# Merging the expert weight streams into larger DMAs and regrouping their arrival semaphores

A Trainium2 kernel in raw Bass, reviewed for correctness before it was run.

## The reference

~~~python
import jax
import jax.numpy as jnp
from jax import lax
import numpy as np
D_MODEL = 1024
BATCH = 1
SEQ = 256
DEPTH = 1
CHUNK = 64
D_MIX = D_MODEL
D_CONV = D_MIX // 2
D_LRU = D_MIX - D_CONV
CONV_GROUPS = 8
LRU_HEADS = 8
LRU_HEAD_DIM = D_LRU // LRU_HEADS
SHORT_CONV_WIDTH = 3
LRU_CONV_WIDTH = 4
LRU_C = 8.0
IN_COLS = 3 * D_CONV + 2 * D_LRU
N_EXPERTS = 32
TOP_K = 4
D_EXPERT = D_MODEL
SWIGLU_LIMIT = 7.0
SWIGLU_ALPHA = 1.702
EXPERT_BLOCK = 256
LN_EPS = 1e-5
DEEPNORM_ALPHA = (2.0 * DEPTH) ** 0.25
DEEPNORM_BETA = (8.0 * DEPTH) ** -0.25
kernel_name = "hybrid_conv_rglru_moe_deepnorm"
def _layer_norm(x, g, b):
    xf = x.astype(jnp.float32)
    mu = jnp.mean(xf, axis=-1, keepdims=True)
    var = jnp.mean(jnp.square(xf - mu), axis=-1, keepdims=True)
    return ((xf - mu) * lax.rsqrt(var + LN_EPS) * g.astype(jnp.float32) + b.astype(jnp.float32)).astype(x.dtype)
def _causal_depthwise_conv(u, w):
    k = w.shape[0]
    return lax.conv_general_dilated(
        u, w[:, None, :].astype(u.dtype), window_strides=(1,), padding=[(k - 1, 0)],
        dimension_numbers=('NWC', 'WIO', 'NWC'), feature_group_count=u.shape[-1])
def _linear_recurrence_combine(left, right):
    a_l, b_l = left
    a_r, b_r = right
    return a_l * a_r, a_r * b_l + b_r
def _rg_lru(u, w_r, b_r, w_i, b_i, lam):
    bsz, seq, width = u.shape
    uh = u.reshape(bsz, seq, LRU_HEADS, LRU_HEAD_DIM)
    r = jax.nn.sigmoid((jnp.einsum('bshi,hij->bshj', uh, w_r).reshape(bsz, seq, width) + b_r).astype(jnp.float32))
    i = jax.nn.sigmoid((jnp.einsum('bshi,hij->bshj', uh, w_i).reshape(bsz, seq, width) + b_i).astype(jnp.float32))
    log_a = -LRU_C * r * jax.nn.softplus(-lam.astype(jnp.float32))
    a = jnp.exp(log_a)
    b = jnp.sqrt(-jnp.expm1(2.0 * log_a)) * (i * u.astype(jnp.float32))
    _, h = lax.associative_scan(_linear_recurrence_combine, (a, b), axis=1)
    return h.astype(u.dtype)
def _mixer(x, w_in, conv_w, lru_conv_w, lru_conv_b, w_rgate, b_rgate, w_igate, b_igate, lru_lambda, w_out):
    proj = jnp.einsum('bsd,dc->bsc', x, w_in)
    c_b, c_c, c_h, r_x, r_g = jnp.split(
        proj, [D_CONV, 2 * D_CONV, 3 * D_CONV, 3 * D_CONV + D_LRU], axis=-1)
    y_conv = c_b * _causal_depthwise_conv(c_c * c_h, conv_w)
    u = _causal_depthwise_conv(r_x, lru_conv_w) + lru_conv_b
    y_lru = _rg_lru(u, w_rgate, b_rgate, w_igate, b_igate, lru_lambda) * jax.nn.gelu(r_g)
    mix = jnp.concatenate([y_conv, y_lru], axis=-1)
    return jnp.einsum('bsc,cd->bsd', mix, w_out)
def _moe(x, w_router, b_router, w_gu, b_gu, w_dn, b_dn):
    bsz, seq, d = x.shape
    n_tok = bsz * seq
    n_assign = n_tok * TOP_K
    n_blocks = -(-n_assign // EXPERT_BLOCK) + N_EXPERTS
    xt = x.reshape(n_tok, d)
    logits = (xt @ w_router + b_router).astype(jnp.float32)
    top_v, top_e = lax.top_k(logits, TOP_K)
    gates = jax.nn.softmax(top_v, axis=-1).astype(x.dtype)
    flat_e = top_e.reshape(-1)
    order = jnp.argsort(flat_e)
    e_sorted = flat_e[order]
    counts = jnp.bincount(flat_e, length=N_EXPERTS)
    padded = (counts + EXPERT_BLOCK - 1) // EXPERT_BLOCK * EXPERT_BLOCK
    pad_end = jnp.cumsum(padded)
    pad_start = pad_end - padded
    grp_start = jnp.cumsum(counts) - counts
    dest = pad_start[e_sorted] + jnp.arange(n_assign) - grp_start[e_sorted]
    x_pad = jnp.zeros((n_blocks * EXPERT_BLOCK, d), x.dtype).at[dest].set(xt[order // TOP_K])
    block_e = jnp.minimum(
        jnp.searchsorted(pad_end, jnp.arange(n_blocks) * EXPERT_BLOCK, side='right'), N_EXPERTS - 1)
    def expert_block(args):
        xb, e = args
        h = xb @ w_gu[e] + b_gu[e]
        h_glu = jnp.minimum(h[:, :D_EXPERT], SWIGLU_LIMIT)
        h_lin = jnp.clip(h[:, D_EXPERT:], -SWIGLU_LIMIT, SWIGLU_LIMIT)
        act = h_glu * jax.nn.sigmoid(SWIGLU_ALPHA * h_glu) * (h_lin + 1.0)
        return act @ w_dn[e] + b_dn[e]
    y_pad = lax.map(expert_block, (x_pad.reshape(n_blocks, EXPERT_BLOCK, d), block_e))
    y_pad = y_pad.reshape(n_blocks * EXPERT_BLOCK, d)
    slot = jnp.zeros((n_assign,), dest.dtype).at[order].set(dest)
    y = y_pad[slot].reshape(n_tok, TOP_K, d)
    return jnp.einsum('tkd,tk->td', y, gates).reshape(bsz, seq, d)
def setup_inputs(seed: int = 0) -> dict:
    key = jax.random.key(seed)
    ks = jax.random.split(key, 22)
    f32 = jnp.float32
    nrm = lambda k, shape, s: jax.random.normal(k, shape, f32) * s
    u = jax.random.uniform(ks[11], (DEPTH, D_LRU), f32, minval=0.9, maxval=0.999)
    s = u ** (1.0 / LRU_C)
    lru_lambda = jnp.log(s) - jnp.log1p(-s)
    return {
        "x": nrm(ks[0], (BATCH, SEQ, D_MODEL), 1.0),
        "w_in": nrm(ks[1], (DEPTH, D_MODEL, IN_COLS), D_MODEL ** -0.5),
        "conv_w": nrm(ks[2], (DEPTH, SHORT_CONV_WIDTH, D_CONV), SHORT_CONV_WIDTH ** -0.5),
        "lru_conv_w": nrm(ks[3], (DEPTH, LRU_CONV_WIDTH, D_LRU), LRU_CONV_WIDTH ** -0.5),
        "lru_conv_b": nrm(ks[4], (DEPTH, D_LRU), 0.01),
        "w_rgate": nrm(ks[5], (DEPTH, LRU_HEADS, LRU_HEAD_DIM, LRU_HEAD_DIM), LRU_HEAD_DIM ** -0.5),
        "b_rgate": nrm(ks[6], (DEPTH, D_LRU), 0.01),
        "w_igate": nrm(ks[7], (DEPTH, LRU_HEADS, LRU_HEAD_DIM, LRU_HEAD_DIM), LRU_HEAD_DIM ** -0.5),
        "b_igate": nrm(ks[8], (DEPTH, D_LRU), 0.01),
        "lru_lambda": lru_lambda,
        "w_out": nrm(ks[9], (DEPTH, D_MIX, D_MODEL), D_MIX ** -0.5 * DEEPNORM_BETA),
        "ln1_g": 1.0 + nrm(ks[10], (DEPTH, D_MODEL), 0.02),
        "ln1_b": nrm(ks[12], (DEPTH, D_MODEL), 0.02),
        "w_router": nrm(ks[13], (DEPTH, D_MODEL, N_EXPERTS), D_MODEL ** -0.5),
        "b_router": nrm(ks[14], (DEPTH, N_EXPERTS), 0.01),
        "w_gate_up": nrm(ks[15], (DEPTH, N_EXPERTS, D_MODEL, 2 * D_EXPERT), D_MODEL ** -0.5),
        "b_gate_up": nrm(ks[16], (DEPTH, N_EXPERTS, 2 * D_EXPERT), 0.01),
        "w_down": nrm(ks[17], (DEPTH, N_EXPERTS, D_EXPERT, D_MODEL), D_EXPERT ** -0.5 * DEEPNORM_BETA),
        "b_down": nrm(ks[18], (DEPTH, N_EXPERTS, D_MODEL), 0.01),
        "ln2_g": 1.0 + nrm(ks[19], (DEPTH, D_MODEL), 0.02),
        "ln2_b": nrm(ks[20], (DEPTH, D_MODEL), 0.02),
    }
def reference(x, w_in, conv_w, lru_conv_w, lru_conv_b, w_rgate, b_rgate, w_igate, b_igate, lru_lambda,
              w_out, ln1_g, ln1_b, w_router, b_router, w_gate_up, b_gate_up, w_down, b_down, ln2_g, ln2_b):
    for l in range(DEPTH):
        mixed = _mixer(x, w_in[l], conv_w[l], lru_conv_w[l], lru_conv_b[l], w_rgate[l], b_rgate[l],
                       w_igate[l], b_igate[l], lru_lambda[l], w_out[l])
        x = _layer_norm(DEEPNORM_ALPHA * x + mixed, ln1_g[l], ln1_b[l])
        ffn = _moe(x, w_router[l], b_router[l], w_gate_up[l], b_gate_up[l], w_down[l], b_down[l])
        x = _layer_norm(DEEPNORM_ALPHA * x + ffn, ln2_g[l], ln2_b[l])
    return x
_drawn_inputs = setup_inputs
def setup_inputs(seed=0):
    import zlib
    import numpy as np
    out = dict(_drawn_inputs(seed))
    spreads = {}
    factors = {'lru_conv_b': 3.111,
     'b_rgate': 64.0,
     'b_igate': 44.491,
     'b_router': 3.451,
     'b_gate_up': 8.0,
     'b_down': 8.0,
     'ln2_g': 8.054,
     'ln2_b': 8.37}
    for name, (base, spread) in spreads.items():
        noise = np.random.default_rng([zlib.crc32(name.encode()), seed]).standard_normal(out[name].shape)
        drawn = base * np.exp(spread * noise) if base else spread * noise
        out[name] = jnp.asarray(drawn.astype(out[name].dtype))
    for name, factor in factors.items():
        out[name] = (out[name] * factor).astype(out[name].dtype)
    return out
~~~

## The kernel before

This version passed the check below.

Parts that the change does not touch are left out, as marked.

~~~python
from contextlib import ExitStack
import concourse.bass as bass
from concourse import mybir
F32 = mybir.dt.float32
BF16 = mybir.dt.bfloat16
I32 = mybir.dt.int32
U32 = mybir.dt.uint32
ALU = mybir.AluOpType
ACT = mybir.ActivationFunctionType
AX = mybir.AxisListType
P = 128
SLOTS = 32
GROUPS = P // SLOTS
LRU_C = 8.0
SWIGLU_LIMIT = 7.0
SWIGLU_ALPHA = 1.702
LN_EPS = 1e-5
TOP_K = 4
GELU_IN = 2.0 * (2.0 / 3.141592653589793) ** 0.5
GELU_CUBE = 0.044715
TINY = 1e-35
def trunk(nc, x, w_in, conv_w, lru_conv_w, lru_conv_b, w_rgate, b_rgate, w_igate, b_igate, lru_lambda, w_out,
          ln1_g, ln1_b, w_router, b_router, w_gate_up, b_gate_up, w_down, b_down, ln2_g, ln2_b, out):
    SEQ, D = x.shape[1], x.shape[2]
    KT = D // P
    TH = SEQ // P
    C = D // 2
    CT = C // P
    E = w_router.shape[2]
    F = w_down.shape[2]
    HD = w_rgate.shape[2]
    CW = conv_w.shape[1]
    LW = lru_conv_w.shape[1]
    alpha = (2.0 * x.shape[0]) ** 0.25
    assert (SEQ, D, E, F) == (256, 1024, 32, 1024) and 2 * HD == P
    QF = F // GROUPS
    MAXB = TOP_K * SEQ // SLOTS + E
    GC = 4
    DC = 2
    GK = KT // GC
    PIECE = 512
    RX, RG, CC, CH, CB = range(5)
    COLS = {RX: 3 * C, RG: 3 * C + C, CC: C, CH: 2 * C, CB: 0}
    with ExitStack() as ctx:
        def sb(name, shape, dt=F32):
            return ctx.enter_context(nc.sbuf_tensor(name, shape, dt))
        def sem(name):
            return ctx.enter_context(nc.semaphore(name))
        gu_buf = sb("gu_buf", [P, 2, KT, 2 * F])
        dn_buf = sb("dn_buf", [P, KT, D])
        xs = sb("xs", [P, TH, D])
        turned = sb("turned", [P, KT, SEQ])
# ... lines 53 to 56 left out
        stack_ident = sb("stack_ident", [P, E])
        slot_iota = sb("slot_iota", [P, GROUPS, SLOTS])
        before = sb("before", [P, P], BF16)
        ones_bf = sb("ones_bf", [P, P], BF16)
# ... lines 61 to 63 left out
        scaled_ident = sb("scaled_ident", [P, P])
        onehot = sb("onehot", [P, TH, GROUPS, SLOTS])
        gated = sb("gated", [P, TH, P])
        back = sb("back", [P, TH * P])
# ... lines 68 to 71 left out
        act_t = sb("act_t", [P, KT, SLOTS])
        bias_sel = sb("bias_sel", [P, GROUPS, SLOTS])
        places = sb("places", [P, TH, E])
        gates = sb("gates", [P, TH, E])
        small = sb("small", [P, 384])
        bounds = sb("bounds", [1, E + 1], I32)
        expert_of = sb("expert_of", [1, P], I32)
        w_piece = gu_buf[:, 1].rearrange("p (s a) (b n) -> p s (a b) n", s=4, n=PIECE)
        piece_slot = {RX: 0, RG: 1, CC: 2, CH: 3, CB: 0}
        w_out_v = gu_buf[:, 1, 2:6].rearrange("p a (b n) -> p (a b) n", n=D)
        scratch = dn_buf[:].rearrange("p q n -> p (q n)")
        at = [0]
        def take(n):
# ... lines 85 to 101 left out
        gates_t = turned_v[:, 2 * QF:2 * QF + SEQ]
        dn_extra = [late[:, 0, :], late[:, 1, :], mix_v[:, D:2 * D], turned_v[:, D:2 * D]]
        ident_v = ident[:].rearrange("p (j e) -> p j e", j=GROUPS)
        sel_bf = bias_sel[:].rearrange("p j s -> p (j s)")[:, 0:E].bitcast(BF16).rearrange("p (h e) -> p h e", h=TH)
        prm = small[:, 0:64]
        N_PRM = CT * (LW + CW + 4)
        off_lw, off_cw, off_lb, off_br, off_bi, off_lam = [CT * v for v in (0, LW, LW + CW, LW + CW + 1, LW + CW + 2, LW + CW + 3)]
        ps = ctx.enter_context(nc.psum_tensor("ps", [P, 8, 512], F32))
        HB, Y0, Y1, TB = 4, 5, 6, 7
        RB, YB = Y0, Y1
# ... lines 112 to 117 left out
        def like(v, tile):
            return tile.rearrange("p (a n) -> p a n", a=2) if len(v.shape) == 3 else tile
        S = {n: sem(n) for n in (
            "x_in0", "x_in1", "params_in", "matrices_in", "router_in", "wout_in0", "wout_in1", "ln1_in", "ln2_in", "bgu_in", "bdn_in", "extra_in", "stored",
            "ident_ok", "consts", "params_zero", "matrices_zero", "closed_zero",
            "params_ps", "params_ok", "xt_ps", "xt_act", "xt_dve", "proj", "rx_sb", "rg_sb", "cc_sb", "u_ok", "lam_ok", "lam_sig",
# ... lines 124 to 128 left out
            "rows_t_ok", "sel_bias", "h_ps", "onehot_ok", "y_sb", "back_sb", "rows_ps", "gated_ok", "back_ps", "act_ok",
            "act_t_sb", "y_ps", "glu_ok", "lin_ok", "scaled_ok", "sig_ok",
            "acc_done", "fin_var", "fin_centred", "fin_rstd", "fin_ok", "dve_link", "pool_link")}
        w_in_s = [sem(f"w_in{i}") for i in range(5)]
        rx2_in = sem("rx2_in")
        gu_in = [[sem(f"gu_in{b}{c}") for c in range(GC)] for b in range(2)]
        dn_in = [sem(f"dn_in{c}") for c in range(DC)]
        gu_used = [sem(f"gu_used{c}") for c in range(GC - 1)] + [S["h_ps"]]
        dn_used = [sem("dn_used0"), S["y_ps"]]
        gu_src = w_gate_up[0].rearrange("e (p k) n -> e p (k n)", p=P)
        dn_src = w_down[0].rearrange("e (p q) n -> e p (q n)", p=P)
        DK = KT // DC
        GRUN, DRUN = GK * 2 * F, DK * D
        def gu_chunk(b, c):
            return gu_buf[:, b, GK * c:GK * (c + 1), :].rearrange("p k n -> p (k n)")
        def dn_chunk(c):
            return dn_buf[:, DK * c:DK * (c + 1), :].rearrange("p q n -> p (q n)")
        w_in_src = w_in[0].rearrange("(k p) n -> p k n", p=P)
        w_out_src = w_out[0].rearrange("(k p) n -> p k n", p=P)
        x_src = x[0].rearrange("(h p) d -> p h d", p=P)
        out_dst = out[0].rearrange("(h p) d -> p h d", p=P)
        block = ctx.enter_context(nc.Block())
        @block.sync
        def _(sp):
            def load_gu(e, b, c):
                return sp.dma_start(gu_chunk(b, c), gu_src[e][:, GRUN * c:GRUN * (c + 1)]).then_inc(gu_in[b][c], 16)
            def load_dn(e, c):
                return sp.dma_start(dn_chunk(c), dn_src[e][:, DRUN * c:DRUN * (c + 1)]).then_inc(dn_in[c], 16)
            for h in range(TH):
                sp.dma_start(xs[:, h, :], x_src[:, h, :]).then_inc(S[f"x_in{h}"], 16)
            sp.wait_ge(S["params_zero"], 1)
            row = 0
            for src, n in ((lru_conv_w[0].rearrange("k (i p) -> (k i) p", p=P), LW), (conv_w[0].rearrange("k (i p) -> (k i) p", p=P), CW),
                           (lru_conv_b[0].rearrange("(i p) -> i p", p=P), 1), (b_rgate[0].rearrange("(i p) -> i p", p=P), 1),
                           (b_igate[0].rearrange("(i p) -> i p", p=P), 1), (lru_lambda[0].rearrange("(i p) -> i p", p=P), 1)):
                sp.dma_start(params_in[row:row + n * CT, :], src).then_inc(S["params_in"], 16)
                row += n * CT
            half_p = PIECE // 2
            sp.dma_start(w_piece[:, piece_slot[RX], :, 0:half_p], w_in_src[:, :, COLS[RX]:COLS[RX] + half_p]).then_inc(w_in_s[RX], 16)
            sp.dma_start(w_piece[:, piece_slot[RX], :, half_p:], w_in_src[:, :, COLS[RX] + half_p:COLS[RX] + PIECE]).then_inc(rx2_in, 16)
            for i in (RG, CC, CH):
                sp.dma_start(w_piece[:, piece_slot[i]], w_in_src[:, :, COLS[i]:COLS[i] + PIECE]).then_inc(w_in_s[i], 16)
            sp.wait_ge(S["proj"], 1)
            sp.dma_start(w_piece[:, piece_slot[CB]], w_in_src[:, :, COLS[CB]:COLS[CB] + PIECE]).then_inc(w_in_s[CB], 16)
            for c in range(2):
                load_gu(0, 0, c)
            sp.wait_ge(S["proj"], 2)
            sp.dma_start(w_out_v[:, 0:CT], w_out_src[:, CT:KT]).then_inc(S["wout_in0"], 16)
            for c in range(2, GC):
                load_gu(0, 0, c)
            sp.wait_ge(S["gates_ps"], 2)
            sp.dma_start(late[:, 0, :], ln1_g[0:1, :].to_broadcast([P, D])).then_inc(S["ln1_in"], 16)
            sp.dma_start(late[:, 1, :], ln1_b[0:1, :].to_broadcast([P, D])).then_inc(S["ln1_in"], 16)
            sp.wait_ge(S["proj"], 3)
            sp.dma_start(w_out_v[:, CT:KT], w_out_src[:, 0:CT]).then_inc(S["wout_in1"], 16)
            sp.wait_ge(S["proj"], 4)
            load_gu(1, 1, 3)
            sp.wait_ge(S["proj"], 5)
            load_gu(1, 1, 0)
            bias_src = b_gate_up[0].rearrange("e (two j n) -> j e two n", two=2, j=GROUPS)
            for j in range(GROUPS):
                sp.dma_start(b_gu[E * j:E * (j + 1), :].rearrange("p (two n) -> p two n", two=2), bias_src[j]).then_inc(S["bgu_in"], 16)
            def load_extra(j):
                sp.dma_start(dn_extra[j], dn_src[1][:, D * j:D * (j + 1)]).then_inc(S["extra_in"], 16)
            load_extra(3)
            sp.wait_ge(S["mix_lru"], 1)
            sp.wait_ge(S["mix_conv"], 2)
            for c in range(DC):
                load_dn(0, c)
            sp.wait_ge(S["lru_out_ps"], 1)
            load_gu(1, 1, 1)
            sp.wait_ge(S["out_ps"], 2 * TH)
            load_gu(1, 1, 2)
            sp.wait_ge(S["x1_ok"], 2 * TH)
            load_extra(0)
            load_extra(1)
            sp.wait_ge(S["lpart_ps"], 1)
            load_extra(2)
            for j in range(GROUPS):
                sp.dma_start(b_dn[E * j:E * (j + 1), :], b_down[0][:, QF * j:QF * (j + 1)]).then_inc(S["bdn_in"], 16)
            sp.wait_ge(S["bounds_ok"], 1)
            def blocks_before(e):
                return sp.value_load(bounds[0:1, bass.ds(e, 1)], min_val=1, max_val=MAXB)
            def stream_gu(e, b):
                used = blocks_before(e - 1)
                for c in range(GC):
                    sp.wait_ge(gu_used[c], used)
                    sp.dma_start(gu_chunk(b, c),
                                 gu_src[bass.ds(e, 1)].rearrange("o p r -> p (o r)")[:, GRUN * c:GRUN * (c + 1)]).then_inc(gu_in[b][c], 16)
            def stream_dn_chunk(e, c, used):
                sp.wait_ge(dn_used[c], used)
                sp.dma_start(dn_chunk(c), dn_src[bass.ds(e, 1)].rearrange("o p r -> p (o r)")[:, DRUN * c:DRUN * (c + 1)]).then_inc(dn_in[c], 16)
            def stream_dn(e):
                used = blocks_before(e)
                for c in range(DC):
                    stream_dn_chunk(e, c, used)
            stream_gu(2, 0)
            after_0 = blocks_before(1)
            stream_dn_chunk(1, 1, after_0)
            stream_dn_chunk(2, 0, after_0)
            stream_dn_chunk(2, 1, blocks_before(2))
            stream_gu(3, 1)
            with sp.Fori(2, E // 2) as pair:
                stream_dn(pair * 2 - 1)
                stream_gu(pair * 2, 0)
                stream_dn(pair * 2)
                stream_gu(pair * 2 + 1, 1)
            stream_dn(E - 1)
            sp.dma_start(late[:, 0, :], ln2_g[0:1, :].to_broadcast([P, D])).then_inc(S["ln2_in"], 16)
            sp.dma_start(late[:, 1, :], ln2_b[0:1, :].to_broadcast([P, D])).then_inc(S["ln2_in"], 16)
            for h in range(TH):
                for c in range(2):
                    sp.wait_ge(S["fin_ok"], 2 * h + c + 1)
                    sp.dma_start(out_dst[:, h, 512 * c:512 * c + 512], xs[:, h, 512 * c:512 * c + 512]).then_inc(S["stored"], 16)
            sp.wait_ge(S["stored"], 16 * 2 * TH)
        @block.gpsimd
        def _(pool):
            links = [0]
            def link(ins):
                links[0] += 1
                ins.then_inc(S["pool_link"], 1)
                pool.wait_ge(S["pool_link"], links[0])
            nc.gpsimd.memset(params_in, 0.0).then_inc(S["params_zero"], 1)
            link(nc.gpsimd.memset(ident[:], 0.0))
            nc.gpsimd.affine_select(out=ident[:], in_=ident[:], compare_op=ALU.not_equal, fill=1.0, base=0,
                                    pattern=[[-1, P]], channel_multiplier=1).then_inc(S["ident_ok"], 1)
            nc.gpsimd.memset(late[:, 0, 0:CT * P], 0.0).then_inc(S["matrices_zero"], 1)
            nc.gpsimd.memset(late[:, 1, 0:CT * P], 0.0).then_inc(S["matrices_zero"], 1)
            nc.gpsimd.iota(slot_iota[:], pattern=[[0, GROUPS], [1, SLOTS]], base=0, channel_multiplier=0,
                           allow_small_or_imprecise_dtypes=True)
            nc.gpsimd.iota(block_base[:], pattern=[[SLOTS, MAXB + 1]], base=0, channel_multiplier=0,
                           allow_small_or_imprecise_dtypes=True)
            nc.gpsimd.iota(part_iota[:], pattern=[[0, 1]], base=0, channel_multiplier=1,
                           allow_small_or_imprecise_dtypes=True)
            link(nc.gpsimd.memset(gated[:, 0, :], 1.0))
            link(nc.gpsimd.affine_select(out=gated[:, 1, :], in_=gated[:, 0, :], compare_op=ALU.is_gt, fill=0.0, base=0,
                                         pattern=[[1, P]], channel_multiplier=-1))
            nc.gpsimd.tensor_copy(before[:], gated[:, 1, :])
            nc.gpsimd.tensor_copy(ones_bf[:], gated[:, 0, :])
            pool.wait_ge(S["ident_ok"], 1)
            nc.gpsimd.tensor_scalar(scaled_ident[:], ident[:], alpha, None, ALU.mult)
            nc.gpsimd.memset(closed, 0.0).then_inc(S["closed_zero"], 1)
            nc.gpsimd.memset(small[:, 380:382], -0.5).then_inc(S["consts"], 1)
            for h in range(TH):
                pool.wait_ge(S["var_ok"], h + 1)
                nc.gpsimd.tensor_tensor(small[:, 374 + h:375 + h], small[:, 370 + h:371 + h], small[:, 380:381], ALU.pow).then_inc(S["rstd_ok"], 1)
            for h in range(TH):
                pool.wait_ge(S["fin_var"], h + 1)
                nc.gpsimd.tensor_tensor(small[:, 374 + h:375 + h], small[:, 370 + h:371 + h], small[:, 380:381], ALU.pow).then_inc(S["fin_rstd"], 1)
        @block.scalar
        def _(act):
            for b in (0, 2):
                act.wait_ge(S["xt_ps"], b + 1)
                nc.scalar.copy(turned[:, 2 * b:2 * b + 2, :], ps[:, b, :].rearrange("p (k t) -> p k t", k=2)).then_inc(S["xt_act"], 1)
            act.wait_ge(S["matrices_zero"], 2)
            for dst, src in ((wr_bd, w_rgate), (wi_bd, w_igate)):
                heads = src[0].rearrange("(i two) r c -> two r i c", two=2)
                for s in range(2):
                    act.dma_start(dst[HD * s:HD * (s + 1), :, HD * s:HD * (s + 1)], heads[s]).then_inc(S["matrices_in"], 16)
            act.dma_start(wr[:], w_router[0].rearrange("(k p) e -> p k e", p=P)).then_inc(S["router_in"], 16)
            act.dma_start(b_rout[:], b_router[0:1, :].to_broadcast([P, E])).then_inc(S["router_in"], 16)
            act.wait_ge(S["lam_ok"], 1)
            nc.scalar.activation(small[:, 80:84], small[:, 76:80], ACT.Sigmoid).then_inc(S["lam_sig"], 1)
            act.wait_ge(S["proj"], 1)
            for b in range(2):
                nc.scalar.copy(rx[:, 2 * b:2 * b + 2, LW - 1:], ps[:, 4 + b, :].rearrange("p (i t) -> p i t", i=2)).then_inc(S["rx_sb"], 1)
            act.wait_ge(S["proj"], 2)
            for b in range(2):
                nc.scalar.copy(gel[:, 2 * b:2 * b + 2, :], ps[:, 6 + b, :].rearrange("p (i t) -> p i t", i=2)).then_inc(S["rg_sb"], 1)
            for n, (dst, off) in enumerate(((rgate, off_br), (igate, off_bi))):
                act.wait_ge(S["gates_ps"], n + 1)
                act.wait_ge(S["params_ok"], 1)
                for i in range(CT):
                    nc.scalar.activation(dst[:, i, :], half(4 + 2 * n + i // 2, i % 2), ACT.Sigmoid,
                                         bias=prm[:, off + i:off + i + 1]).then_inc(S["gate_sb"], 1)
            act.wait_ge(S["softplus_ok"], 1)
            act.wait_ge(S["gate_sb"], CT)
            for i in range(CT):
                nc.scalar.activation(rgate[:, i, :], rgate[:, i, :], ACT.Tanh, scale=small[:, 64 + i:65 + i]).then_inc(S["tanh_ok"], 1)
            act.wait_ge(S["gelu_in"], 1)
            nc.scalar.activation(gel2, gel2, ACT.Sigmoid, scale=GELU_IN).then_inc(S["gelu_sig"], 1)
            act.wait_ge(S["tanh_kept"], 1)
            nc.scalar.activation(rgate, rgate, ACT.Sqrt).then_inc(S["sqrt_ok"], 1)
            act.wait_ge(S["proj"], 3)
            for b in range(2):
                nc.scalar.copy(cv[:, 2 * b:2 * b + 2, CW - 1:], ps[:, b, :].rearrange("p (i t) -> p i t", i=2)).then_inc(S["cc_sb"], 1)
            for n in range(3):
                act.wait_ge(S["x1t_ps"], n + 1)
# ... lines 317 to 325 left out
            n_blocks = act.value_load(bounds[0:1, E:E + 1], min_val=1, max_val=MAXB)
            with act.Fori(0, n_blocks) as g:
                now = g + 1
                act.wait_ge(S["glu_ok"], now)
                nc.scalar.activation(sig[:], glu[:], ACT.Sigmoid, scale=SWIGLU_ALPHA).then_inc(S["sig_ok"], 1)
                act.wait_ge(S["back_ps"], now)
                nc.scalar.copy(back[:], half(TB, 0)).then_inc(S["back_sb"], 1)
                act.wait_ge(S["y_ps"], now)
                nc.scalar.copy(y_sb, half(YB, 0)).then_inc(S["y_sb"], 1)
        @block.vector
        def _(dve):
            V = nc.vector
# ... lines 338 to 371 left out
            for b in range(2):
                dve.wait_ge(S["rx_sb"], b + 1)
                for k in range(LW - 1, -1, -1):
                    for i in (2 * b, 2 * b + 1):
                        w = prm[:, off_lw + CT * k + i:off_lw + CT * k + i + 1]
                        if k == LW - 1:
                            ins = V.tensor_scalar(u[:, i, :], rx[:, i, k:k + SEQ], w, prm[:, off_lb + i:off_lb + i + 1], ALU.mult, ALU.add)
                        else:
                            ins = V.scalar_tensor_tensor(u[:, i, :], rx[:, i, k:k + SEQ], w, u[:, i, :], ALU.mult, ALU.add)
                    if k:
# ... lines 382 to 410 left out
            for k in range(CW):
                for i in range(CT):
                    w = prm[:, off_cw + CT * k + i:off_cw + CT * k + i + 1]
                    if k == 0:
                        ins = V.tensor_scalar(mix[:, i, :], cv[:, i, k:k + SEQ], w, None, ALU.mult)
                    else:
                        ins = V.scalar_tensor_tensor(mix[:, i, :], cv[:, i, k:k + SEQ], w, mix[:, i, :], ALU.mult, ALU.add)
                link(ins)
            dve.wait_ge(S["proj"], 5)
            for b in range(2):
                V.tensor_tensor(mix[:, 2 * b:2 * b + 2, :], mix[:, 2 * b:2 * b + 2, :],
                                ps[:, 4 + b, :].rearrange("p (i t) -> p i t", i=2), ALU.mult).then_inc(S["mix_conv"], 1)
            final = small[:, 0:48].rearrange("p (h j s) -> p h j s", h=TH, j=GROUPS)
            stats = small[:, 336:360].rearrange("p (h c s) -> p h c s", h=TH, c=2)
            mv = small[:, 360:364].rearrange("p (h s) -> p h s", h=TH)
# ... lines 426 to 492 left out
            ins.then_inc(S["onehot0"], 1)
            V.tensor_copy(bias_sel[:], ident_v[:, :, 0:1].to_broadcast([P, GROUPS, SLOTS])).then_inc(S["sel_bias"], 1)
            dve.wait_ge(S["exp_ok"], 1)
            nb_i = small[:, 64:96].bitcast(I32)
# ... lines 497 to 527 left out
            n_blocks = dve.value_load(bounds[0:1, E:E + 1], min_val=1, max_val=MAXB)
            with dve.Fori(0, n_blocks) as g:
                now = g + 1
                e = dve.value_load(expert_of[0:1, bass.ds(g, 1)], min_val=0, max_val=E - 1)
                e_next = dve.value_load(expert_of[0:1, bass.ds(now, 1)], min_val=0, max_val=E - 1)
                for h in range(TH):
                    ins = V.tensor_scalar(gated[:, h, :], onehot[:, h].rearrange("p j s -> p (j s)"), gates[:, h, bass.ds(e, 1)], None, ALU.mult)
                ins.then_inc(S["gated_ok"], 1)
                dve.wait_ge(S["gated_ok"], now)
                pick(block_base[:, bass.ds(now, 1)], lambda h: places[:, h, bass.ds(e_next, 1)]).then_inc(S["onehot_ok"], 1)
                dve.wait_ge(S["h_ps"], now)
                V.tensor_scalar(glu[:], half(HB, 0), SWIGLU_LIMIT, None, ALU.min).then_inc(S["glu_ok"], 1)
                V.tensor_scalar(lin[:], half(HB, 1), SWIGLU_LIMIT, -SWIGLU_LIMIT, ALU.min, ALU.max).then_inc(S["lin_ok"], 1)
                dve.wait_ge(S["lin_ok"], now)
                V.scalar_tensor_tensor(lin[:], lin[:], 1.0, glu[:], ALU.add, ALU.mult).then_inc(S["scaled_ok"], 1)
                dve.wait_ge(S["scaled_ok"], now)
                dve.wait_ge(S["sig_ok"], now)
                V.tensor_tensor(lin[:], lin[:], sig[:], ALU.mult).then_inc(S["act_ok"], 1)
                dve.wait_ge(S["act_ok"], now)
                V.transpose(act_t[:], in_blocks(lin[:])).then_inc(S["act_t_sb"], 1)
                dve.wait_ge(S["rows_ps"], now)
                V.transpose(rows_t[:], in_blocks(half(RB, 0))).then_inc(S["rows_t_ok"], 1)
                V.tensor_copy(bias_sel[:], ident_v[:, :, bass.ds(e_next, 1)].to_broadcast([P, GROUPS, SLOTS])).then_inc(S["sel_bias"], 1)
                dve.wait_ge(S["back_ps"], now)
            dve.wait_ge(S["ln2_in"], 32)
            dve.wait_ge(S["acc_done"], 1)
            for h in range(TH):
                for j in range(GROUPS):
                    ins = final_stats(h, j)
                link(ins)
# ... lines 558 to 560 left out
        def _(pe):
            T = nc.tensor
            pe.wait_ge(S["ident_ok"], 1)
            def keep_warm(bank, n):
                for _ in range(n):
                    T.matmul(ps[:, bank, 0:P], ident[:], ident[:], start=True, stop=True)
            keep_warm(TB, 5)
            for h in range(TH):
# ... lines 569 to 594 left out
            for n, wt in enumerate((wr_bd, wi_bd)):
                for i in range(CT):
                    ins = T.matmul(half(4 + 2 * n + i // 2, i % 2), wt[:, i, :], u[:, i, :], start=True, stop=True)
                ins.then_inc(S["gates_ps"], 1)
            project(CC, (0, 1))
# ... lines 600 to 608 left out
                                start=(n == 0), stop=(n == KT - 1))
            for n in range(CT):
                for h in range(TH):
                    for c in range(2):
                        ins = mixer_out(n, h, c, CT + n)
            ins.then_inc(S["lru_out_ps"], 1)
            pe.wait_ge(S["mix_conv"], 2)
            pe.wait_ge(S["wout_in1"], 16)
            for h in range(TH):
                for c in range(2):
                    for n in range(CT):
                        ins = mixer_out(CT + n, h, c, n)
                    ins.then_inc(S["out_ps"], 1)
            def start_sum():
                for j in range(GROUPS):
                    for h in range(TH):
                        T.matmul(ps[:, j, QF * h:QF * (h + 1)], scaled_ident[:], xs[:, h, QF * j:QF * (j + 1)],
                                 start=(h == 0), stop=False, skip_group_check=True)
            pe.wait_ge(S["gate_sb"], 2 * CT)
            pe.wait_ge(S["router_in"], 32)
            per = KT // GROUPS
            for h in range(TH):
                for c in range(2):
                    if h and c == 0:
                        keep_warm(Y0, 5)
                    pe.wait_ge(S["x1_ok"], 2 * h + c + 1)
                    for k in range(CT):
                        ins = T.transpose(ps[:, 4 + 2 * h + c, P * k:P * (k + 1)], xs[:, h, P * (CT * c + k):P * (CT * c + k + 1)], ident[:])
                    ins.then_inc(S["x1t_ps"], 1)
                if h == 0:
                    pe.wait_ge(S["x1t_act"], 2)
                else:
                    keep_warm(Y0, 3)
                    pe.wait_ge(S["x1t_act"], 3)
                    pe.wait_ge(S["x1t_dve"], 1)
                for m in range(per):
                    for j in range(GROUPS):
                        ins = T.matmul(ps[SLOTS * j:SLOTS * (j + 1), HB, P * h:P * (h + 1)], wr[:, per * j + m, :], x1t[:, h, per * j + m, :],
                                       start=(m == 0), stop=(m == per - 1))
            ins.then_inc(S["lpart_ps"], 1)
            keep_warm(Y1, 1)
            pe.wait_ge(S["lpart_sb"], 1)
            for h in range(TH):
                ins = T.matmul(ps[:, Y0, E * h:E * (h + 1)], glu[:, P * h:P * (h + 1)], stack_ident[:], start=True, stop=True)
            ins.then_inc(S["logits_ps"], 1)
            keep_warm(Y1, 6)
            pe.wait_ge(S["sel_ok"], 1)
            T.matmul(ps[:, TB, 0:E], before[:], sel_bf[:, 0, :], start=True, stop=True)
            T.matmul(ps[:, TB, E:2 * E], ones_bf[:], sel_bf[:, 0, :], start=True, stop=False)
            T.matmul(ps[:, TB, E:2 * E], before[:], sel_bf[:, 1, :], start=False, stop=True)
            T.matmul(ps[:, TB, 2 * E:3 * E], ones_bf[:], sel_bf[:, 0, :], start=True, stop=False)
            T.matmul(ps[:, TB, 2 * E:3 * E], ones_bf[:], sel_bf[:, 1, :], start=False, stop=True).then_inc(S["rank_ps"], 1)
            def gather():
                for h in range(TH):
                    for j in range(GROUPS):
                        ins = T.matmul(ps[SLOTS * j:SLOTS * (j + 1), Y0, 0:QF], onehot[:, h, 0, :], xs[:, h, QF * j:QF * (j + 1)],
                                       start=(h == 0), stop=(h == TH - 1))
                return ins
            def turn(bank, src):
                for b in range(2):
                    ins = T.transpose(ps[:, bank, P * b:P * (b + 1)], src[:, P * b:P * (b + 1)], ident[:])
                return ins
            def combine(h, stationary, moving):
                for j in range(GROUPS):
                    ins = T.matmul(ps[:, j, QF * h:QF * (h + 1)], stationary[SLOTS * j:SLOTS * (j + 1), P * h:P * (h + 1)],
                                   moving[SLOTS * j:SLOTS * (j + 1), :], start=False, stop=False, skip_group_check=True)
                return ins
            keep_warm(Y1, 4)
            pe.wait_ge(S["onehot0"], 1)
            gather().then_inc(S["rows0_ps"], 1)
            pe.wait_ge(S["closed_ok"], 1)
            T.transpose(ps[:, Y1, 0:P], closed, ident[:]).then_inc(S["closed_ps"], 1)
            pe.wait_ge(S["bgu_in"], 16 * GROUPS)
            keep_warm(HB, 1)
            def turn_gates():
                pe.wait_ge(S["gates_ok"], 1)
                for h in range(TH):
                    for j in range(GROUPS):
                        ins = T.matmul(ps[E * j:E * (j + 1), TB, P * h:P * (h + 1)], gates[:, h, :], ident[:], start=True, stop=True)
                ins.then_inc(S["gates_t_ps"], 1)
            def expert_block(prior, now, b, loads, down, first=False):
                pe.wait_ge(S["sel_bias"], now)
                for j in range(GROUPS):
                    T.matmul(ps[SLOTS * j:SLOTS * (j + 1), HB, :], bias_sel[:, j, :], b_gu, start=True, stop=False)
                pe.wait_ge(S["rows_t_ok"], now)
                for c in range(GC):
                    pe.wait_ge(gu_in[b][c], loads)
                    for k in range(GK * c, GK * (c + 1)):
                        for j in range(GROUPS):
                            ins = T.matmul(ps[SLOTS * j:SLOTS * (j + 1), HB, :],
                                           rows_t[:, k, :],
                                           gu_buf[:, b, k, :].rearrange("p (two n) -> p two n", two=2)[:, :, QF * j:QF * (j + 1)],
                                           start=False, stop=(k == KT - 1))
                    ins.then_inc(gu_used[c], 1)
                    if first and c == 1:
                        turn_gates()
                pe.wait_ge(S["onehot_ok"], now)
                gather().then_inc(S["rows_ps"], 1)
                if first:
                    start_sum()
                else:
                    pe.wait_ge(S["y_sb"], prior)
                    pe.wait_ge(S["back_sb"], prior)
                    for h in range(TH):
                        combine(h, back, y_sb)
                pe.wait_ge(S["gated_ok"], now)
                if first:
                    pe.wait_ge(S["gates_t_ok"], 1)
                turn(TB, gated[:].rearrange("p h n -> p (h n)")).then_inc(S["back_ps"], 1)
                pe.wait_ge(S["act_t_sb"], now)
                for m in range(DC):
                    landed, count, weights = down[m]
                    pe.wait_ge(landed, count)
                    for q in range(DK):
                        for j in range(GROUPS):
                            ins = T.matmul(ps[SLOTS * j:SLOTS * (j + 1), YB, 0:QF], act_t[:, DK * m + q, :],
                                           weights[q][:, QF * j:QF * (j + 1)],
                                           start=(m == 0 and q == 0), stop=(m == DC - 1 and q == DK - 1))
                    ins.then_inc(dn_used[m], 1)
            def down_at(m, count):
                return dn_in[m], count, [dn_buf[:, DK * m + j, :] for j in range(DK)]
            def expert(e, b, loads, down):
                first = pe.value_load(bounds[0:1, bass.ds(e, 1)], min_val=1, max_val=MAXB - 1)
                end = pe.value_load(bounds[0:1, bass.ds(e + 1, 1)], min_val=1, max_val=MAXB)
                with pe.Fori(first, end) as g:
                    expert_block(g, g + 1, b, loads, down)
            down_0 = [down_at(m, 16) for m in range(DC)]
            expert_block(0, 1, 0, 16, down_0, first=True)
            pe.wait_ge(S["bounds_ok"], 1)
            end = pe.value_load(bounds[0:1, 1:2], min_val=1, max_val=MAXB)
            with pe.If(end > 1):
                with pe.Fori(1, end) as g:
                    expert_block(g, g + 1, 0, 16, down_0)
            expert(1, 1, 16, [(S["extra_in"], 16 * GROUPS, dn_extra), down_at(1, 32)])
            def pair_of_experts(pair):
                for b in range(2):
                    e = pair * 2 + b
                    expert(e, b, (pair + 1) * 16, [down_at(0, e * 16), down_at(1, (e + 1) * 16)])
            with pe.Fori(1, E // 2 - 1) as pair:
                pair_of_experts(pair)
            pe.wait_ge(S["bdn_in"], 16 * GROUPS)
            pe.wait_ge(S["gates_t_ok"], 1)
            for h in range(TH):
                combine(h, gates_t, b_dn)
            with pe.Fori(E // 2 - 1, E // 2) as pair:
                pair_of_experts(pair)
            n_blocks = pe.value_load(bounds[0:1, E:E + 1], min_val=1, max_val=MAXB)
            pe.wait_ge(S["y_sb"], n_blocks)
            pe.wait_ge(S["back_sb"], n_blocks)
            combine(0, back, y_sb)
            combine(1, back, y_sb).then_inc(S["acc_done"], 1)
_INS = ["x", "w_in", "conv_w", "lru_conv_w", "lru_conv_b", "w_rgate", "b_rgate", "w_igate", "b_igate", "lru_lambda", "w_out",
        "ln1_g", "ln1_b", "w_router", "b_router", "w_gate_up", "b_gate_up", "w_down", "b_down", "ln2_g", "ln2_b"]
def kernel(**inputs):
    import numpy as _np
    import concourse.bacc as _bacc
    from concourse.bass_utils import run_bass_kernel_spmd as _run
    nc = _bacc.Bacc("TRN2", target_bir_lowering=False, num_devices=1)
    arrays, args = {}, []
    for name in _INS:
        a = _np.ascontiguousarray(inputs[name])
        arrays[f"in_{name}_dram"] = a
        args.append(nc.dram_tensor(f"in_{name}_dram", a.shape, mybir.dt.from_np(a.dtype), kind="ExternalInput").ap())
    shape = _np.shape(inputs["x"])
    args.append(nc.dram_tensor("out_0_dram", shape, F32, kind="ExternalOutput").ap())
    trunk(nc, *args)
    r = _run(nc, [arrays], core_ids=[0])
    return r.results[0]["out_0_dram"]
~~~

## The change

The change cuts the number of weight DMAs issued in the expert loop. From expert 4 on, gate/up weights arrive as two halves instead of four quarters. From expert 3 on, down weights arrive as one transfer, and only the last two experts keep split down loads to shorten the tail. Arrival is counted on the odd `gu_in[b][1]`, `gu_in[b][3]` and on `dn_in[1]`, and the opening transfers for experts 1 to 3 are counted on the same semaphores so that one formula serves every pair.

~~~diff
--- before.py
+++ after.py
@@ -213,28 +213,42 @@
                 used = blocks_before(e - 1)
                 for c in range(GC):
                     sp.wait_ge(gu_used[c], used)
                     sp.dma_start(gu_chunk(b, c),
-                                 gu_src[bass.ds(e, 1)].rearrange("o p r -> p (o r)")[:, GRUN * c:GRUN * (c + 1)]).then_inc(gu_in[b][c], 16)
-            def stream_dn_chunk(e, c, used):
+                                 gu_src[bass.ds(e, 1)].rearrange("o p r -> p (o r)")[:, GRUN * c:GRUN * (c + 1)]).then_inc(gu_in[b][c | 1], 16)
+            def stream_gu_halves(e, b):
+                used = blocks_before(e - 1)
+                for c in (1, 3):
+                    sp.wait_ge(gu_used[c], used)
+                    sp.dma_start(gu_buf[:, b, GK * (c - 1):GK * (c + 1), :].rearrange("p k n -> p (k n)"),
+                                 gu_src[bass.ds(e, 1)].rearrange("o p r -> p (o r)")[:, GRUN * (c - 1):GRUN * (c + 1)]).then_inc(gu_in[b][c], 16)
+            def stream_dn_chunk(e, c, used, landed):
                 sp.wait_ge(dn_used[c], used)
-                sp.dma_start(dn_chunk(c), dn_src[bass.ds(e, 1)].rearrange("o p r -> p (o r)")[:, DRUN * c:DRUN * (c + 1)]).then_inc(dn_in[c], 16)
+                sp.dma_start(dn_chunk(c), dn_src[bass.ds(e, 1)].rearrange("o p r -> p (o r)")[:, DRUN * c:DRUN * (c + 1)]).then_inc(landed, 16)
             def stream_dn(e):
+                sp.wait_ge(S["y_ps"], blocks_before(e))
+                sp.dma_start(dn_buf[:].rearrange("p q n -> p (q n)"),
+                             dn_src[bass.ds(e, 1)].rearrange("o p r -> p (o r)")).then_inc(dn_in[1], 16)
+            def stream_dn_parts(e):
                 used = blocks_before(e)
                 for c in range(DC):
-                    stream_dn_chunk(e, c, used)
+                    stream_dn_chunk(e, c, used, dn_in[c])
             stream_gu(2, 0)
             after_0 = blocks_before(1)
-            stream_dn_chunk(1, 1, after_0)
-            stream_dn_chunk(2, 0, after_0)
-            stream_dn_chunk(2, 1, blocks_before(2))
+            stream_dn_chunk(1, 1, after_0, dn_in[1])
+            stream_dn_chunk(2, 0, after_0, dn_in[1])
+            stream_dn_chunk(2, 1, blocks_before(2), dn_in[1])
             stream_gu(3, 1)
-            with sp.Fori(2, E // 2) as pair:
+            with sp.Fori(2, E // 2 - 1) as pair:
                 stream_dn(pair * 2 - 1)
-                stream_gu(pair * 2, 0)
+                stream_gu_halves(pair * 2, 0)
                 stream_dn(pair * 2)
-                stream_gu(pair * 2 + 1, 1)
-            stream_dn(E - 1)
+                stream_gu_halves(pair * 2 + 1, 1)
+            stream_dn(E - 3)
+            stream_gu_halves(E - 2, 0)
+            stream_dn_parts(E - 2)
+            stream_gu_halves(E - 1, 1)
+            stream_dn_parts(E - 1)
             sp.dma_start(late[:, 0, :], ln2_g[0:1, :].to_broadcast([P, D])).then_inc(S["ln2_in"], 16)
             sp.dma_start(late[:, 1, :], ln2_b[0:1, :].to_broadcast([P, D])).then_inc(S["ln2_in"], 16)
             for h in range(TH):
                 for c in range(2):
@@ -685,15 +699,16 @@
                 for h in range(TH):
                     for j in range(GROUPS):
                         ins = T.matmul(ps[E * j:E * (j + 1), TB, P * h:P * (h + 1)], gates[:, h, :], ident[:], start=True, stop=True)
                 ins.then_inc(S["gates_t_ps"], 1)
-            def expert_block(prior, now, b, loads, down, first=False):
+            def expert_block(prior, now, b, halves, loads, down, first=False):
                 pe.wait_ge(S["sel_bias"], now)
                 for j in range(GROUPS):
                     T.matmul(ps[SLOTS * j:SLOTS * (j + 1), HB, :], bias_sel[:, j, :], b_gu, start=True, stop=False)
                 pe.wait_ge(S["rows_t_ok"], now)
                 for c in range(GC):
-                    pe.wait_ge(gu_in[b][c], loads)
+                    if not halves or c % 2 == 0:
+                        pe.wait_ge(gu_in[b][c | 1 if halves else c], loads)
                     for k in range(GK * c, GK * (c + 1)):
                         for j in range(GROUPS):
                             ins = T.matmul(ps[SLOTS * j:SLOTS * (j + 1), HB, :],
                                            rows_t[:, k, :],
@@ -726,33 +741,35 @@
                                            start=(m == 0 and q == 0), stop=(m == DC - 1 and q == DK - 1))
                     ins.then_inc(dn_used[m], 1)
             def down_at(m, count):
                 return dn_in[m], count, [dn_buf[:, DK * m + j, :] for j in range(DK)]
-            def expert(e, b, loads, down):
+            def expert(e, b, halves, loads, down):
                 first = pe.value_load(bounds[0:1, bass.ds(e, 1)], min_val=1, max_val=MAXB - 1)
                 end = pe.value_load(bounds[0:1, bass.ds(e + 1, 1)], min_val=1, max_val=MAXB)
                 with pe.Fori(first, end) as g:
-                    expert_block(g, g + 1, b, loads, down)
+                    expert_block(g, g + 1, b, halves, loads, down)
             down_0 = [down_at(m, 16) for m in range(DC)]
-            expert_block(0, 1, 0, 16, down_0, first=True)
+            expert_block(0, 1, 0, False, 16, down_0, first=True)
             pe.wait_ge(S["bounds_ok"], 1)
             end = pe.value_load(bounds[0:1, 1:2], min_val=1, max_val=MAXB)
             with pe.If(end > 1):
                 with pe.Fori(1, end) as g:
-                    expert_block(g, g + 1, 0, 16, down_0)
-            expert(1, 1, 16, [(S["extra_in"], 16 * GROUPS, dn_extra), down_at(1, 32)])
-            def pair_of_experts(pair):
+                    expert_block(g, g + 1, 0, False, 16, down_0)
+            expert(1, 1, False, 16, [(S["extra_in"], 16 * GROUPS, dn_extra), down_at(1, 32)])
+            def pair_of_experts(pair, parts):
                 for b in range(2):
                     e = pair * 2 + b
-                    expert(e, b, (pair + 1) * 16, [down_at(0, e * 16), down_at(1, (e + 1) * 16)])
+                    whole = (e + 2) * 16
+                    down = [down_at(0, (b + 2) * 16), down_at(1, whole)] if parts else [(dn_in[1], whole, down_at(0, 0)[2]), down_at(1, whole)]
+                    expert(e, b, True, (pair + 2) * 16, down)
             with pe.Fori(1, E // 2 - 1) as pair:
-                pair_of_experts(pair)
+                pair_of_experts(pair, False)
             pe.wait_ge(S["bdn_in"], 16 * GROUPS)
             pe.wait_ge(S["gates_t_ok"], 1)
             for h in range(TH):
                 combine(h, gates_t, b_dn)
             with pe.Fori(E // 2 - 1, E // 2) as pair:
-                pair_of_experts(pair)
+                pair_of_experts(pair, True)
             n_blocks = pe.value_load(bounds[0:1, E:E + 1], min_val=1, max_val=MAXB)
             pe.wait_ge(S["y_sb"], n_blocks)
             pe.wait_ge(S["back_sb"], n_blocks)
             combine(0, back, y_sb)
~~~

## The check

The check is the build for the chip, then a run in the instruction-level simulator with its race detector on. The run must end, and the outputs must be finite and agree with the reference within bounds. The ways it can end:

A. it passes
B. a data race: two accesses to the same memory (SBUF, PSUM or DRAM) that nothing orders, a PSUM bank conflict among them
C. a semaphore race: a wait that different increments can meet, or an increment or clear that is not ordered with a wait and can change what the wait sees
D. deadlock or hang: instructions wait on each other for ever, whether the build finds the cycle, the simulator stops, or the run times out
E. NaN or inf turns up in an output or on the way
F. wrong values: finite, but they differ from the reference by more than the check allows
G. a read of memory that was never written or still holds another tile's data, or an access out of bounds
H. the build refuses the kernel: no space, an operand or instruction that the hardware rules do not allow, or a check of the builder such as low-precision accumulation
I. the chip stops the program with an error

## The review, before the run

**Final counts.** `gu_in[0][1]` holds 16 after expert 0. `stream_gu(2, 0)` adds 32 through `c | 1`, giving 48, which is `(pair + 2) * 16` for pair 1. Each later half adds 16, so pair 15 waits for 272 = 48 + 14·16. The other three odd semaphores match.

`dn_in[1]` reaches 16 (expert 0), 32, 48 and 64 (expert 2), and `whole = (e + 2) * 16` is 64. Expert 29 needs 496, expert 30 needs 512 and expert 31 needs 528, all reached. `dn_in[0]` goes 16, 32, 48 against `(b + 2) * 16`. The totals are right, so no hang comes from arithmetic.

**SP trip coverage.** `Fori(2, E // 2 - 1)` handles down 3..28 and gate/up 4..29. The tail handles down 29, gate/up 30, down 30, gate/up 31, down 31. Nothing is skipped or doubled.

**Buffer reuse.** A half waits for `gu_used[1]` or `gu_used[3]`, which PE raises after both quarters are read. `stream_dn` waits for `y_ps`, raised after both down chunks. Overwrites are therefore ordered.

**Shapes and calls.** Both new transfers are [128, 8192] fp32 on each side. `c | 1 if halves else c` parses as intended. All callers pass `halves` in the right position.

**Intermediate waits on shared semaphores (least trust).** SP issues these two together:

`stream_dn_chunk(1, 1, after_0, dn_in[1])`
`stream_dn_chunk(2, 0, after_0, dn_in[1])`

Both are gated only by expert 0 being finished, so both can be in flight at once. Expert 1 waits with `down_at(1, 32)`. The semaphore already holds 16, so any 16 further increments satisfy that wait. They may come from expert 1's chunk 1, from expert 2's chunk 0, or from a mixture such as 8 + 8.

Only the first transfer fills the bytes expert 1 reads. The old code counted the second on `dn_in[0]`, so 32 had one meaning. The Trainium skill's DMA page says that sixteen engines finish independently and that two in-flight DMAs sharing one semaphore can pass a wait early. Being issued from the same SP queue does not repair this. Expert 2's wait for 64 is sound because it needs every increment.

**Same pattern on gate/up.** `stream_gu(2, 0)` with c = 0 waits for `gu_used[0]` to reach `blocks_before(1)`, then increments `gu_in[0][1]`. PE raises `gu_used[0]` before it executes `pe.wait_ge(gu_in[0][1], 16)` for quarter 1 of that same block.

If expert 0 has one block, nothing orders that new increment after the wait. Nor does anything order `load_gu(0, 0, 1)` before it, because PE has so far waited only on `gu_in[0][0]`. With more blocks the last wait is still concurrent with the increment. Quarter 2 onto `gu_in[0][3]` repeats this, as does `stream_gu(3, 1)` against expert 1's waits. Before the change, each quarter's increment followed its own quarter's use.

**Later experts.** From expert 3 on, the next increment of `dn_in[1]` follows `y_ps`, and the next of each gate/up half follows that half's use. Splitting the tail onto `dn_in[0]` and `dn_in[1]` is also ordered.

**Values.** In the likely timing the older transfer lands first and the numbers are right. Arithmetic, PSUM banks and accumulation groups are unchanged. The danger is what the detector sees: a threshold that several unordered increments can reach. The old kernel's one-semaphore-per-load style (`x_in0`/`x_in1`, `rx2_in`, `wout_in0`/`wout_in1`) avoided such thresholds.

Chances: A 16%, B 6%, C 73%, D 2%, E 0.5%, F 1%, G 0.5%, H 0.5%, I 0.5%.
Forecast: C

## The result

The version failed with a semaphore race.

~~~text
SemaphoreRace: PE (I-1493) waits for semaphore $203 dn_in1 >= 32, which can be met by SP (I-133) (incremented it to 32) and also by SP (I-135) (incremented it to 48): on hardware the wait may pass after either.
~~~

## The repair

A later version passed the same check. Against the failing version:

~~~diff
--- before.py
+++ after.py
@@ -229,19 +229,19 @@
                 sp.dma_start(dn_buf[:].rearrange("p q n -> p (q n)"),
                              dn_src[bass.ds(e, 1)].rearrange("o p r -> p (o r)")).then_inc(dn_in[1], 16)
             def stream_dn_parts(e):
                 used = blocks_before(e)
                 for c in range(DC):
                     stream_dn_chunk(e, c, used, dn_in[c])
             stream_gu(2, 0)
             after_0 = blocks_before(1)
             stream_dn_chunk(1, 1, after_0, dn_in[1])
-            stream_dn_chunk(2, 0, after_0, dn_in[1])
+            stream_dn_chunk(2, 0, after_0, dn_in[0])
             stream_dn_chunk(2, 1, blocks_before(2), dn_in[1])
             stream_gu(3, 1)
             with sp.Fori(2, E // 2 - 1) as pair:
                 stream_dn(pair * 2 - 1)
                 stream_gu_halves(pair * 2, 0)
                 stream_dn(pair * 2)
                 stream_gu_halves(pair * 2 + 1, 1)
             stream_dn(E - 3)
             stream_gu_halves(E - 2, 0)
@@ -694,19 +694,19 @@
             T.transpose(ps[:, Y1, 0:P], closed, ident[:]).then_inc(S["closed_ps"], 1)
             pe.wait_ge(S["bgu_in"], 16 * GROUPS)
             keep_warm(HB, 1)
             def turn_gates():
                 pe.wait_ge(S["gates_ok"], 1)
                 for h in range(TH):
                     for j in range(GROUPS):
                         ins = T.matmul(ps[E * j:E * (j + 1), TB, P * h:P * (h + 1)], gates[:, h, :], ident[:], start=True, stop=True)
                 ins.then_inc(S["gates_t_ps"], 1)
-            def expert_block(prior, now, b, halves, loads, down, first=False):
+            def expert_block(prior, now, b, halves, loads, down, whole=False, first=False):
                 pe.wait_ge(S["sel_bias"], now)
                 for j in range(GROUPS):
                     T.matmul(ps[SLOTS * j:SLOTS * (j + 1), HB, :], bias_sel[:, j, :], b_gu, start=True, stop=False)
                 pe.wait_ge(S["rows_t_ok"], now)
                 for c in range(GC):
                     if not halves or c % 2 == 0:
                         pe.wait_ge(gu_in[b][c | 1 if halves else c], loads)
                     for k in range(GK * c, GK * (c + 1)):
                         for j in range(GROUPS):
@@ -725,48 +725,50 @@
                     pe.wait_ge(S["y_sb"], prior)
                     pe.wait_ge(S["back_sb"], prior)
                     for h in range(TH):
                         combine(h, back, y_sb)
                 pe.wait_ge(S["gated_ok"], now)
                 if first:
                     pe.wait_ge(S["gates_t_ok"], 1)
                 turn(TB, gated[:].rearrange("p h n -> p (h n)")).then_inc(S["back_ps"], 1)
                 pe.wait_ge(S["act_t_sb"], now)
+                if whole:
+                    pe.wait_ge(down[1][0], down[1][1])
                 for m in range(DC):
                     landed, count, weights = down[m]
                     pe.wait_ge(landed, count)
                     for q in range(DK):
                         for j in range(GROUPS):
                             ins = T.matmul(ps[SLOTS * j:SLOTS * (j + 1), YB, 0:QF], act_t[:, DK * m + q, :],
                                            weights[q][:, QF * j:QF * (j + 1)],
                                            start=(m == 0 and q == 0), stop=(m == DC - 1 and q == DK - 1))
                     ins.then_inc(dn_used[m], 1)
             def down_at(m, count):
                 return dn_in[m], count, [dn_buf[:, DK * m + j, :] for j in range(DK)]
-            def expert(e, b, halves, loads, down):
+            def expert(e, b, halves, loads, down, whole=False):
                 first = pe.value_load(bounds[0:1, bass.ds(e, 1)], min_val=1, max_val=MAXB - 1)
                 end = pe.value_load(bounds[0:1, bass.ds(e + 1, 1)], min_val=1, max_val=MAXB)
                 with pe.Fori(first, end) as g:
-                    expert_block(g, g + 1, b, halves, loads, down)
+                    expert_block(g, g + 1, b, halves, loads, down, whole)
             down_0 = [down_at(m, 16) for m in range(DC)]
             expert_block(0, 1, 0, False, 16, down_0, first=True)
             pe.wait_ge(S["bounds_ok"], 1)
             end = pe.value_load(bounds[0:1, 1:2], min_val=1, max_val=MAXB)
             with pe.If(end > 1):
                 with pe.Fori(1, end) as g:
                     expert_block(g, g + 1, 0, False, 16, down_0)
             expert(1, 1, False, 16, [(S["extra_in"], 16 * GROUPS, dn_extra), down_at(1, 32)])
             def pair_of_experts(pair, parts):
                 for b in range(2):
                     e = pair * 2 + b
-                    whole = (e + 2) * 16
-                    down = [down_at(0, (b + 2) * 16), down_at(1, whole)] if parts else [(dn_in[1], whole, down_at(0, 0)[2]), down_at(1, whole)]
-                    expert(e, b, True, (pair + 2) * 16, down)
+                    whole = (e + 1) * 16
+                    down = [down_at(0, (b + 3) * 16), down_at(1, whole)] if parts else [down_at(0, 32), down_at(1, whole)]
+                    expert(e, b, True, (pair + 2) * 16, down, not parts)
             with pe.Fori(1, E // 2 - 1) as pair:
                 pair_of_experts(pair, False)
             pe.wait_ge(S["bdn_in"], 16 * GROUPS)
             pe.wait_ge(S["gates_t_ok"], 1)
             for h in range(TH):
                 combine(h, gates_t, b_dn)
             with pe.Fori(E // 2 - 1, E // 2) as pair:
                 pair_of_experts(pair, True)
             n_blocks = pe.value_load(bounds[0:1, E:E + 1], min_val=1, max_val=MAXB)
~~~

## Which parts matter

Each of these was run through the same check:

- only the part of the repair at lines 238 to 238 (from `stream_dn_chunk(2, 0, after_0, dn_in[1])`) of the failing version: deadlocked ("DeadlockException: Deadlock detected! / simulate(): machine quiescent with 46 timeline(s) still parked — deadlock: /   core 0 I-1625: parked on DeviceAcquire { device: Engine { engine: PE, component: WAIT_STAGE }, role: OTHER, parts: DeviceParts { mask: 65535, mode: 0 } }")
- the repair without its part at lines 734 to 734 (from `for m in range(DC):`) of the failing version: failed with a data race ("RaceCondition: Single-core race (core 0) / READ(dn_buf) without proper synchronization with prior op WRITE(dn_buf) that updates dn_in1 to 64, but this READ only waited on dn_in1 >= 48. The prior op is SDMA packets on HWDGE queue of SP (qSPDynamicHW) engines 0,1,2,3,4,5,6,7,8,9,10,11,12,13,14,15 (#51 on engine 0). / Prior Instruction I-191 :  SP DMACopy out=[dt.float32@dn_buf_set:[[8192, 128], [1, 8192]], R64[SP_bcreg0_lo:SP_bcreg0_hi]] in=[dt.float32@in_w_down_dram_set:R[SP_tmp_189][[8192, 128], [1, 8192]], R64[SP_bcreg0_lo:SP_bcreg0_hi]] queue=qSPDynami")
- the repair without its part at lines 749 to 749 (from `expert_block(g, g + 1, b, halves, loads, down)`) of the failing version: failed with a data race ("RaceCondition: Single-core race (core 0) / READ(dn_buf) without proper synchronization with prior op WRITE(dn_buf) that updates dn_in1 to 64, but this READ only waited on dn_in1 >= 48. The prior op is SDMA packets on HWDGE queue of SP (qSPDynamicHW) engines 0,1,2,3,4,5,6,7,8,9,10,11,12,13,14,15 (#51 on engine 0). / Prior Instruction I-191 :  SP DMACopy out=[dt.float32@dn_buf_set:[[8192, 128], [1, 8192]], R64[SP_bcreg0_lo:SP_bcreg0_hi]] in=[dt.float32@in_w_down_dram_set:R[SP_tmp_189][[8192, 128], [1, 8192]], R64[SP_bcreg0_lo:SP_bcreg0_hi]] queue=qSPDynami")
- the repair without its part at lines 761 to 763 (from `whole = (e + 2) * 16`) of the failing version: deadlocked ("DeadlockException: Deadlock detected! / simulate(): machine quiescent with 46 timeline(s) still parked — deadlock: /   core 0 I-1625: parked on DeviceAcquire { device: Engine { engine: PE, component: WAIT_STAGE }, role: OTHER, parts: DeviceParts { mask: 65535, mode: 0 } }")
- only the part of the repair at lines 703 to 703 (from `def expert_block(prior, now, b, halves, loads, down, first=False):`) of the failing version: failed with a semaphore race, as before
- only the part of the repair at lines 745 to 745 (from `def expert(e, b, halves, loads, down):`) of the failing version: failed with a semaphore race, as before

## Why

**The fault.** Two neighbouring lines in the SP stream now count on one semaphore:

`stream_dn_chunk(1, 1, after_0, dn_in[1])`
`stream_dn_chunk(2, 0, after_0, dn_in[1])`

Both are gated only by expert 0 having finished (`dn_used[1]` and `dn_used[0]` at `after_0`). The one wait between them, on `dn_used[0]`, is already met when the first is released, because PE raises `dn_used[0]` before `dn_used[1]` in every block. Both transfers can therefore be in flight together.

`dn_in[1]` stands at 16 after expert 0. The first transfer takes it to 32 and the second to 48. The only wait on `dn_in[1]` for 32 is expert 1's `down_at(1, 32)`, and of these two transfers expert 1 reads only the first one's bytes. That matches the message: the wait for `dn_in1 >= 32` "can be met by" I-133, which reached 32, and by I-135, which reached 48. In the earlier kernel the second transfer counted on `dn_in[0]`, so 32 had one meaning.

**What removes it.** The repaired line `stream_dn_chunk(2, 0, after_0, dn_in[0])` takes the second transfer off the shared semaphore. The next increment of `dn_in[1]` is then expert 2's chunk 1, gated on `dn_used[1]` at `blocks_before(2)`. PE raises that only after expert 1's last wait for 32. The wait now has one possible meaning, so this is a cure and not a silencing of the check.

**Why that line alone deadlocks.** It leaves every later `dn_in[1]` total 16 lower. The old formula `whole = (e + 2) * 16` still asks for 64 at expert 2, where the semaphore stops at 48.

- On PE, expert 2 stands at that wait, before the matmuls that raise `y_ps`.
- On SP, the next increment is the first `stream_dn` of the pair loop, for expert 3. It follows `stream_dn_chunk(2, 1, ...)` and `stream_gu(3, 1)`, and it first waits for `y_ps` to reach `blocks_before(3)`, which needs expert 2's blocks.

Each waits for the other. The run without lines 761 to 763 stopped at the same PE instruction, I-1625. The reading as expert 2's wait comes from the arithmetic; the message does not name the semaphore.

**The new counts.** `whole = (e + 1) * 16` gives 48 for expert 2, 64 for expert 3 and 512 for expert 31. `dn_in[0]` is 32 after expert 2's chunk 0, then 48 and 64 for the split tail, matching `(b + 3) * 16`.

**Why the early wait is needed.** One rolled loop serves expert 2, loaded in two parts, and experts 3 to 29, loaded whole. `down_at(0, 32)` is a real wait for expert 2 but is already met for all later ones. Without the wait at 734, expert 3 can read chunk 0 before its whole transfer has landed. The run's message agrees: a write that "updates dn_in1 to 64, but this READ only waited on dn_in1 >= 48". Dropping line 749 disables the same wait and gives the same race.

Lines 703 and 745 only carry the flag. Alone, each leaves the semaphore race as it was.

**Not settled.** The repair keeps `gu_in[b][c | 1]` in `stream_gu`, and it passes. In `stream_gu(2, 0)`, quarter 0's increment can follow `gu_used[0]`, which PE raises before its own wait on `gu_in[0][1]`; quarter 2 stands likewise to `gu_in[0][3]`. The check did not object with these inputs; the runs do not say why, nor whether another split of blocks would differ.

## On a chip

It could do harm: the Trainium skill's page on DMA bandwidth and descriptors says that the engines of a DMA finish independently and that two in-flight DMAs on one semaphore let a wait pass early, with stale partitions observed on trn2. Here some engines could have finished both transfers while others still owe expert 1's chunk, so PE would multiply with expert 0's down weights left in part of `dn_buf`. No run on a chip is shown.

## The review in hindsight

The review was right in letter and place. The deciding step was to ask what else could raise `dn_in[1]` while expert 1 waits for 32: "Both are gated only by expert 0 being finished, so both can be in flight at once." It then named both transfers and the wait, which the message repeats, and the older kernel's separate semaphore.

Two statements went too far. The review said the increments might come wholly "from expert 2's chunk 0". Both transfers are full 128-partition DMAs from SP, and each engine's increment is strongly ordered after its earlier writes. Sixteen increments from the second therefore imply that the first has landed. Only the mixture, such as 8 + 8, is dangerous.

"Same pattern on gate/up" put `gu_in` on the same footing. The repair leaves `c | 1` untouched and passes, so the check did not treat it as the same fault. For `stream_gu(3, 1)` the claim was wrong: SP has by then waited, in `stream_dn_chunk(2, 1, ...)`, for `y_ps` at `blocks_before(2)`, which PE raises after all of expert 1's waits. For `stream_gu(2, 0)` it overlooked that PE has already waited for all of `wout_in1`, a 128-partition transfer that SP issues after expert 0's four quarters; by the same strong ordering those quarters have landed. The remark "With more blocks the last wait is still concurrent with the increment" also missed that PE had already passed that threshold in an earlier block, so a later increment cannot be what lets it through.

## What to carry to other kernels

When loads are merged onto fewer semaphores, list for each wait every increment that can land before it is met; a correct final total does not make an intermediate threshold safe. Two DMAs that can be in flight together need separate semaphores unless each wait that their increments can meet asks for the full count of both.
Moving one increment then shifts every later count on both semaphores: here the one-line fix alone deadlocked. Where one rolled loop serves differently loaded trips, check that each trip, before it reads any bytes, waits for the transfer that fills them.
